# Two-layer hybrid attention network with routed expert layers

A Trainium2 kernel in Tile, and a series of changes to it. Each change is traced through the code, then its result is given.

The kernel runs two layers, each a mixer (`even` or `odd`) followed by `moe`, on a residual `h` that stays in SBUF. Weight chunks are loaded on the sync queue into a ring of 22 slots of tag `w`. The `Slots` class counts `live` and `reserve` so that `pump` starts a load only when the count leaves room, and `alloc` draws working tiles from the same ring. `Weights` splits each chunk into a high and a low part for three-product matmuls, and matmuls accumulate in PSUM tiles of tags `pa`, `pb` and `pc`. `moe` picks experts per token, gathers token rows by one-hot matmuls, runs eight groups of four experts (`qd`, `es`), and scatters the weighted results back; data dependencies, slot releases and `issue_after` edges order the engines.

## The inputs

The reference program's inputs, by name, type and shape:

~~~text
x: float32 [1, 256, 1024]
positions: int32 [1, 256]
hgrn_lb_logits: float32 [2, 512]
norm_mix: float32 [2, 1024]
norm_ffn: float32 [2, 1024]
even_w_in: float32 [1, 1024, 3592]
even_w_out: float32 [1, 1024, 1024]
fox_f_bias: float32 [1, 8]
hgrn_out_norm: float32 [1, 64]
fox_q_norm: float32 [1, 64]
fox_k_norm: float32 [1, 64]
odd_w_in: float32 [1, 1024, 3072]
odd_w_out: float32 [1, 1024, 1024]
diff_q_norm: float32 [1, 64]
diff_k_norm: float32 [1, 64]
diff_lambda_q1: float32 [1, 64]
diff_lambda_k1: float32 [1, 64]
diff_lambda_q2: float32 [1, 64]
diff_lambda_k2: float32 [1, 64]
diff_subln: float32 [1, 128]
moe_router_group: float32 [2, 1024, 4]
moe_router_expert: float32 [2, 4, 1024, 8]
moe_w_gate: float32 [2, 4, 8, 1024, 512]
moe_w_up: float32 [2, 4, 8, 1024, 512]
moe_w_down: float32 [2, 4, 8, 512, 1024]
~~~

## The kernel

This version passes the check below. Parts that the changes do not touch are left out, as marked.

~~~python
import math
from contextlib import ExitStack
import concourse.bass as bass
import concourse.tile as tile
from concourse import mybir
from concourse._compat import with_exitstack
F32 = mybir.dt.float32
F32R = mybir.dt.float32r
I32 = mybir.dt.int32
U32 = mybir.dt.uint32
AF = mybir.ActivationFunctionType
ALU = mybir.AluOpType
AX = mybir.AxisListType
PSUM = bass.MemoryType.PSUM
P = 128
D = 1024
S = 256
NT = S // P
KD = D // P
FE = 512
NE = 32
CAP = 32
NEXTRA = 2 * S // CAP
EPS = 1e-6
NEG = -1e30
LAMBDA_INIT = 0.8 - 0.6 * math.exp(-0.3)
SLOTS = 22
SPLIT = (5, 6)
RES0 = 11 + SPLIT[0]
RES1 = 8 + SPLIT[1]
C_ID, C_EPS, C_ONE, C_HP, C_KM, C_N0 = 0, 128, 129, 130, 132, 134
C_TRI, C_CM, C_LVL, C_SEL, C_IOTA, C_INV = 134, 262, 390, 582, 646, 902
C_E, C_G, C_PAD, C_SUM, C_N = 934, 966, 998, 1038, 1070
V_GM, V_GR, V_GF, V_LB, V_HG, V_SUB, V_LAM, V_FB = 0, 16, 32, 48, 56, 57, 58, 62
V_FQ, V_FK, V_DQ, V_DK, V_N = 70, 71, 72, 136, 200
def _pi2():
    out, rest = [6.28125], 2.0 * math.pi - 6.28125
    for q in (2.0 ** -17, 2.0 ** -27):
        out.append(math.floor(rest / q) * q)
        rest -= out[-1]
    return out + [rest]
PI2 = _pi2()
class Slots:
    def __init__(self, nc, pool, chunks, n, reserve):
        self.nc, self.pool, self.chunks, self.n = nc, pool, chunks, n
        self.live, self.reserve = 0, reserve
        self.issued, self.taken = [], 0
    def tile(self, dt=F32):
        return self.pool.tile([P, 2048], dt, name="w", tag="w", bufs=self.n)
    def alloc(self, dt=F32):
        assert self.reserve > 0
        self.reserve -= 1
        self.live += 1
        return self.tile(dt)
    def hold(self):
        t = self.alloc()
        self.nc.gpsimd.memset(t[:, 0:1], 0.0)
        return t
    def halves(self):
        t = self.hold()
        return t[:, 0:1024], t[:, 1024:2048]
    def free(self, n=1, keep=0):
        self.live -= n
        self.reserve += keep
        self.pump()
    def pump(self, most=1000):
        while most > 0 and self.live + self.reserve < self.n and len(self.issued) < len(self.chunks):
            src, k = self.chunks[len(self.issued)]
            w = self.tile().rearrange("p (k f) -> p k f", k=k)
            self.nc.sync.dma_start(out=w, in_=src)
            self.issued.append(w)
            self.live += 1
            most -= 1
    def take(self):
        self.taken += 1
        return self.issued[self.taken - 1]
class Banks:
    def __init__(self, a, b):
        self.t = (a, b)
    def __getitem__(self, i):
        return self.t[i[1]][i[0], i[2]]
@with_exitstack
def hybrid_kernel(ctx: ExitStack, tc: tile.TileContext, x, pos, vec, wr, wbf, const,
                  w_in0, w_out0, w_in1, w_out1, w_gate, w_up, w_down, out):
    nc = tc.nc
    V, A, G, T = nc.vector, nc.scalar, nc.gpsimd, nc.tensor
    cst = ctx.enter_context(tc.tile_pool(name="cst", bufs=1))
    ring = ctx.enter_context(tc.tile_pool(name="ring", bufs=SLOTS))
    sc = ctx.enter_context(tc.tile_pool(name="sc", bufs=2))
    ps = ctx.enter_context(tc.tile_pool(name="ps", bufs=2, space=PSUM))
    n_small = [0]
    def s2(shape):
        return sc.tile(shape, F32, name="s2", tag="s2", bufs=5)
    def sm(shape, dt=F32):
        n_small[0] += 1
        few = math.prod(shape[1:]) <= 8
        return sc.tile(shape, dt, name=f"sm{n_small[0]}", tag="few" if few else "sm", bufs=16 if few else 7)
    def pa(shape):
        return ps.tile(shape, F32, name="pa", tag="pa", bufs=4)
    def pb(shape):
        return ps.tile(shape, F32, name="pb", tag="pb", bufs=2)
    def pc():
        return Banks(*[ps.tile([P, 512], F32, name="pc", tag="pc", bufs=2) for _ in range(2)])
    h = cst.tile([P, NT, D], F32, name="h")
    ct = cst.tile([P, C_N], F32, name="ct")
    vt = cst.tile([P, V_N], F32, name="vt")
    posi = cst.tile([P, NT], I32, name="posi")
    wrt = cst.tile([P, KD, 40], F32, name="wrt")
    own = cst.tile([P, 512], F32, name="own")
    rope_t = own.rearrange("p (i t d) -> p i t d", i=4, t=NT)
    RB, bo = own[:, 0:S], own[:, S:S + P]
    wbt = own[:, 384:448].rearrange("p (k c) -> p k c", k=KD)
    RA = cst.tile([P, NT, NE], F32, name="RA")
    CW = cst.tile([P, NT, NE], F32, name="CW")
    tab = cst.tile([1, 2 * NEXTRA + 1], I32, name="tab")
    wbh = cst.tile([P, 2, KD, 8], F32R, name="wbh")
    rsm = cst.tile([P, NT], F32, name="rsm")
# ... lines 118 to 130 left out
    def cols(w, j):
        v = w.rearrange("(k p) f -> p k f", p=P)
        return [(v[:, 4 * a:4 * a + 4, 512 * j:512 * j + 512], 4) for a in range(2)]
    def cols_T(w, j):
        v = w.rearrange("(k p) f -> p k f", p=P)
        return [(v[:, :, 512 * j + 256 * a:512 * j + 256 * a + 256], 8) for a in range(2)]
    def rows(w, j):
        v = w.rearrange("(k p) c -> p k c", p=P)
        return [(v[:, 2 * j:2 * j + 2, :], 2)]
    gate_v = w_gate.rearrange("l g e (p k) f -> (l g e) p k f", k=KD)
    up_v = w_up.rearrange("l g e (p k) f -> (l g e) p k f", k=KD)
    down_v = w_down.rearrange("l g e (p k) f -> (l g e) p k f", k=4)
    def experts(l):
        r = []
        for e in range(NE):
            i = l * NE + e
            r += [(v[i][:, 4 * a:4 * a + 4, :], 4) for v in (gate_v, up_v) for a in range(2)]
            r += [(down_v[i][:, :, 512 * a:512 * a + 512], 4) for a in range(2)]
        return r
    chunks = cols_T(w_in0, 1) + cols_T(w_in0, 0)
    for j in (4, 5, 2, 6):
        chunks += cols(w_in0, j)
    chunks += cols_T(w_in0, 3)
    for j in (2, 3, 0, 1):
        chunks += rows(w_out0, j)
    chunks += experts(0)
    for j in (0, 2, 1, 3, 4, 5):
        chunks += cols(w_in1, j)
    for j in range(4):
        chunks += rows(w_out1, j)
    chunks += experts(1)
    R = Slots(nc, ring, chunks, SLOTS, RES0)
# ... lines 163 to 166 left out
    nc.sync.dma_start(out=posi, in_=pos)
    def router(l):
        nc.sync.dma_start(out=wrt, in_=wr[:, l])
        G.tensor_tensor(out=wrt, in0=wrt, in1=vt[:, V_GR + 8 * l:V_GR + 8 * l + 8].unsqueeze(2).broadcast_to([P, KD, 40]),
                        op=ALU.mult)
    router(0)
    R.pump()
    def rstd_of(dst, ssq, n):
        A.activation(out=dst, in_=ssq, func=AF.Ln, scale=1.0 / n, bias=eps)
        return A.activation(out=dst, in_=dst, func=AF.Exp, scale=-0.5)
    def transposed(gain):
        uh, ul = (R.alloc(F32R).rearrange("p (k s) -> p k s", k=KD) for _ in range(2))
        for t in range(NT):
            for n in range(2):
                pt = pb([P, 4, P])
                for k in range(4):
                    T.transpose(out=pt[:, k, :], in_=h[:, t, 512 * n + P * k:512 * n + P * k + P], identity=ident)
                d = (slice(None), slice(4 * n, 4 * n + 4), slice(t * P, (t + 1) * P))
                g = s2([P, 4, P])
                V.tensor_tensor(out=g, in0=pt, in1=gain[:, 4 * n:4 * n + 4].unsqueeze(2).broadcast_to([P, 4, P]),
                                op=ALU.mult)
                a = A.copy(out=uh[d], in_=g)
                v = V.tensor_tensor(out=ul[d], in0=g, in1=uh[d].bitcast(F32), op=ALU.subtract)
        return lambda k, a=0, b=S: (uh[:, k, a:b], ul[:, k, a:b]), a, v
    def norm_factors():
        for t in range(NT):
            ss = sm([P, 2])
            for n in range(2):
                c = slice(512 * n, 512 * n + 512)
                junk = s2([P, 512])
                A.activation(out=junk, in_=h[:, t, c], func=AF.Square, accum_out=ss[:, n:n + 1])
            rs = rsm[:, t:t + 1]
            V.tensor_tensor(out=rs, in0=ss[:, 0:1], in1=ss[:, 1:2], op=ALU.add)
            rstd_of(rs, rs, D)
    def mm3(out, lhsT, rhs, start, stop):
        T.matmul(out=out, lhsT=lhsT[0], rhs=rhs[0], start=start, stop=False)
        T.matmul(out=out, lhsT=lhsT[0], rhs=rhs[1], start=False, stop=False)
        return T.matmul(out=out, lhsT=lhsT[1], rhs=rhs[0], start=False, stop=stop)
    class Weights:
        def __init__(self, n, slots):
            self.n, self.free = n, slots
            self.ready, self.rest = [], []
            self.ahead()
        def ahead(self):
            while self.n > 0 and self.free > 0:
                self.n -= 1
                self.free -= 1
                last = len(self.rest) == 1
                if not last:
                    w = R.take()
                    k = w.shape[1]
                    self.rest = [w[:, :, i * P:i * P + P] if k == KD else w[:, i * k // 2:(i + 1) * k // 2, :]
                                 for i in range(2)]
                w = self.rest.pop(0)
                t = R.alloc(F32R)
                hi, lo = (t[:, 1024 * i:1024 * i + 1024].rearrange("p (k f) -> p k f", k=w.shape[1]) for i in range(2))
                A.copy(out=hi, in_=w)
                V.tensor_tensor(out=lo, in0=w, in1=hi.bitcast(F32), op=ALU.subtract)
                if last:
                    R.free(1)
                self.ready.append((hi, lo))
        def next(self):
            self.ahead()
            return self.ready.pop(0)
        def done(self):
            self.free += 1
            R.free(1, keep=1 if self.n > 0 else 0)
    def proj_tok(uT, W):
        pts = [pa([P, 512]) for _ in range(NT)]
        def part(t, k, w):
            W.last = mm3(pts[t], uT(k, t * P, (t + 1) * P), [x[:, k % 2, :] for x in w], k == 0, k == KD - 1)
        for b in range(2):
            w = W.next()
            for k in (2 * b, 2 * b + 1):
                for t in range(NT):
                    part(t, k, w)
            W.done()
        w = W.next(), W.next()
        for t in range(NT):
            for k in range(4, 8):
                part(t, k, w[k // 2 - 2])
                if t == 1 and k % 2 == 1:
                    W.done()
        return pts
    def proj_T(uT, W):
        pt = pa([P, 2, S])
        for m in range(2):
            hi, lo = W.next()
            for k in range(KD):
                mm3(pt[:, m, :], (hi[:, k, :], lo[:, k, :]), uT(k), k == 0, k == KD - 1)
            W.done()
        return pt
    def keep_busy(n):
        pt = pb([P, 512])
        for _ in range(n):
            last = T.matmul(out=pt, lhsT=ident, rhs=ct[:, 0:512], start=True, stop=True)
        return last
    def head_norm(pt, t):
        pv = pt.rearrange("p (n d) -> p n d", d=64)
        sq = s2([P, 8, 64])
        A.activation(out=sq, in_=pv, func=AF.Square, scale=rsm[:, t:t + 1])
        ss = sm([P, 8])
        V.tensor_reduce(out=ss, in_=sq, axis=AX.X, op=ALU.add)
        rs = sm([P, 8])
        rstd_of(rs, ss, 64)
        V.tensor_scalar(out=rs, in0=rs, scalar1=rsm[:, t:t + 1], scalar2=None, op0=ALU.mult)
        qn = s2([P, 8, 64])
        V.tensor_tensor(out=qn, in0=pv, in1=rs.unsqueeze(2).broadcast_to([P, 8, 64]), op=ALU.mult)
        return qn
    def transpose_heads(qn, dst, t, gain=None):
        pt = pb([P, 4, P])
        q2 = qn.rearrange("p n d -> p (n d)")
        for m in range(4):
            T.transpose(out=pt[:, m, :], in_=q2[:, m * P:(m + 1) * P], identity=ident)
        if gain is None:
            A.copy(out=dst[:, :, t * P:(t + 1) * P], in_=pt)
        else:
            A.mul(out=dst[:, :, t * P:(t + 1) * P], in_=pt, mul=gain)
    def scores(qT, kT, m, L, bias0, bias1):
# ... lines 286 to 308 left out
        return rc
    def p_transposed(probs, PT):
        pt = pc()
        for i, pr in enumerate(probs):
            for b in range(3):
                T.transpose(out=pt[:, i, b * P:(b + 1) * P], in_=pr[:, b * P:(b + 1) * P], identity=ident)
        A.copy(out=PT[:, 0, :], in_=pt[:, 0, 0:384])
        V.tensor_copy(out=PT[:, 1, :], in_=pt[:, 1, 0:384])
    def apply_probs(ot, v0, v1, p0, p1):
        n = range(len(ot))
        for i in n:
            T.matmul(out=ot[i][:, 0:P], lhsT=v0[i], rhs=p0[i][:, 0:P], start=True, stop=True)
        for i in n:
            T.matmul(out=ot[i][:, P:S], lhsT=v0[i], rhs=p0[i][:, P:S], start=True, stop=False)
        for i in n:
            T.matmul(out=ot[i][:, P:S], lhsT=v1[i], rhs=p1[i], start=False, stop=True)
    def maps():
        x = [R.hold() for _ in range(3)]
        PT = [w[:, 768 * i:768 * i + 768].rearrange("p (n c) -> p n c", n=2) for w in x[0:2] for i in range(2)]
        Ls = [[x[2][:, 384 * (2 * i + j):384 * (2 * i + j) + 384] for j in range(2)] for i in range(2)]
        Ls.append([w[:, 1536:1920] for w in x[0:2]])
        return PT, Ls
    class OutProj:
        def __init__(self, W):
            self.acc = [pc(), Banks(pa([P, 512]), pa([P, 512]))]
            self.W = W
        def mm(self, t, n, k, start, stop):
            o, w = self.o
            return mm3(self.acc[t][:, n, :], [a[:, k, t * P:(t + 1) * P] for a in o],
                       [a[:, 0, 512 * n:512 * n + 512] for a in w], start, stop)
        def block(self, o, k, start):
            self.o = o, self.W.next()
            for t in range(NT):
                for n in range(2):
                    self.mm(t, n, k, start, False)
            self.W.done()
        def first(self, o):
            for k in range(4):
                self.block(o, k, k == 0)
            R.free(1)
        def second(self, o):
            for k in range(2):
                self.block(o, k, False)
            self.w = [(o, self.W.next()) for _ in range(2)]
        def finish(self, t, n):
            for k in range(2):
                self.o = self.w[k]
                m = self.mm(t, n, 2 + k, False, k == 1)
            c = slice(512 * n, 512 * n + 512)
            V.tensor_tensor(out=h[:, t, c], in0=h[:, t, c], in1=self.acc[t][:, n, :], op=ALU.add)
            return m
        def done(self):
            for _ in range(2):
                self.W.done()
            R.free(1)
    def even():
        v4 = lambda a: a.rearrange("p (m t) -> p m t", m=4)
        uT, ia, iv = transposed(vt[:, V_GM:V_GM + 8])
        W = Weights(36, SPLIT[0])
        with tc.issue_after(ia.ins):
            norm_factors()
        pr = pb([P, S])
        for t in range(NT):
            T.matmul(out=pr[:, t * P:(t + 1) * P], lhsT=rsm[:, t:t + 1].broadcast_to([P, P]), rhs=ident, start=True,
                     stop=True)
        A.copy(out=RB, in_=pr)
        rb = RB.unsqueeze(1).broadcast_to([P, 2, S])
        lb = sm([P, 4])
        oml = sm([P, 4])
        m_ = sm([P, 4])
        e2 = sm([P, 2, 4])
        with tc.issue_after(ia.ins), tc.issue_after(iv.ins):
            lbl = vt[:, V_LB:V_LB + 8].rearrange("p (r m) -> p r m", r=2)
            V.tensor_tensor(out=m_, in0=lbl[:, 0, :], in1=lbl[:, 1, :], op=ALU.max)
# ... lines 383 to 387 left out
            V.tensor_scalar(out=oml, in0=lb, scalar1=-1.0, scalar2=1.0, op0=ALU.mult, op1=ALU.add)
            A.copy(out=wbh[:, 0], in_=wbt)
            V.tensor_tensor(out=wbh[:, 1], in0=wbt, in1=wbh[:, 0].bitcast(F32), op=ALU.subtract)
            for i in range(2):
                r = slice(64 * i, 64 * i + 64)
                V.tensor_copy(out=bo[r].rearrange("p (a b) -> p a b", a=2),
                              in_=hpc[r].unsqueeze(2).broadcast_to([64, 2, 64]))
        f_, B_ = R.halves()
        q_, Aq_ = R.halves()
        Ts, g_ = R.halves()
        STh = [v4(a) for a in R.halves()]
        S1_, va_ = R.halves()
        qT_, kT_ = R.halves()
        oa_ = Ts
        f, B, q, Aq, g, oa, qT, kT = (v4(a) for a in (f_, B_, q_, Aq_, g_, oa_, qT_, kT_))
        ST1 = S1_.rearrange("p (a m t) -> p a m t", a=2, m=4)
        D32 = s2([P, 2, 8, 32])
        for a in (D32, STh[0], STh[1], ST1):
            G.memset(a, 0.0)
        PT, Ls = maps()
        for m2 in range(2):
            c = slice(2 * m2, 2 * m2 + 2)
            V.tensor_tensor(out=f[:, c, :], in0=proj_T(uT, W), in1=rb, op=ALU.mult)
            A.activation(out=f[:, c, :], in_=f[:, c, :], func=AF.Sigmoid)
            for mm in (2 * m2, 2 * m2 + 1):
# ... lines 413 to 498 left out
        def level128():
            pt = pc()
            for m in range(4):
                for hp in range(2):
                    r = slice(64 * hp, 64 * hp + 64)
                    T.matmul(out=pt[:, hp, m * P:(m + 1) * P], lhsT=B[r, m, 0:P], rhs=Aq[r, m, P:S],
                             start=True, stop=True)
            for hp in range(2):
                A.copy(out=STh[hp][:, :, P:S], in_=pt[:, hp, :].rearrange("p (m x) -> p m x", m=4))
# ... lines 508 to 528 left out
        def softmax(m):
            L = Ls[m % 3]
# ... lines 531 to 552 left out
        oA, oB = (tuple(v4(a[:, 1024 * i:1024 * i + 1024]) for i in range(2)) for a in [R.alloc(F32R), R.alloc(F32R)])
        def pv(m, v, s0, s1):
            ot = pb([P, S])
            c = [slice((2 * m + hp) * 64, (2 * m + hp) * 64 + 64) for hp in range(2)]
            apply_probs([ot[64 * hp:64 * hp + 64] for hp in range(2)], [v[:, 0, i] for i in c], [v[:, 1, i] for i in c],
                        [s0(hp) for hp in range(2)], [s1(hp) for hp in range(2)])
            return ot
        for m in range(4):
            ot = pv(m, va, lambda hp: STh[hp][:, m, :], lambda hp: ST1[:, hp, m, :])
            sq = s2([P, S])
            A.activation(out=sq, in_=ot, func=AF.Square)
            pn = pb([P, S])
            T.matmul(out=pn, lhsT=bo, rhs=sq, start=True, stop=True)
            rs = s2([P, S])
            rstd_of(rs, pn, 64)
            V.scalar_tensor_tensor(out=oa[:, m, :], in0=ot, scalar=vt[:, V_HG:V_HG + 1], in1=rs, op0=ALU.mult,
                                   op1=ALU.mult)
        vb = qT_.rearrange("p (t c) -> p t c", t=NT)
        for t, pt in enumerate(proj_tok(uT, W)):
            A.mul(out=vb[:, t, :], in_=pt, mul=rsm[:, t:t + 1])
        R.free(2)
        for m in range(4):
            ot = pv(m, vb, lambda hp: PT[m][:, hp, 0:S], lambda hp: PT[m][:, hp, S:384])
            A.copy(out=oB[0][:, m, :], in_=ot)
            V.tensor_tensor(out=oB[1][:, m, :], in0=ot, in1=oB[0][:, m, :].bitcast(F32), op=ALU.subtract)
        for m2 in range(2):
            c = slice(2 * m2, 2 * m2 + 2)
            gc, oc = g[:, c, :], oa[:, c, :]
            V.tensor_tensor(out=gc, in0=proj_T(uT, W), in1=rb, op=ALU.mult)
            V.tensor_tensor(out=oc, in0=oc, in1=gc, op=ALU.mult)
            A.activation(out=gc, in_=gc, func=AF.Exp, scale=-1.0)
            A.activation(out=gc, in_=gc, func=AF.Ln, bias=one)
            A.activation(out=gc, in_=gc, func=AF.Exp, scale=-1.0)
            V.tensor_tensor(out=oc, in0=oc, in1=gc, op=ALU.mult)
            A.copy(out=oA[0][:, c, :], in_=oc)
            V.tensor_tensor(out=oA[1][:, c, :], in0=oc, in1=oA[0][:, c, :].bitcast(F32), op=ALU.subtract)
        R.free(6, keep=1)
        op = OutProj(W)
        op.first(oB)
        R.free(1)
        op.second(oA)
        return op
    def rope_tables():
        posf = sm([P, NT])
        V.tensor_copy(out=posf, in_=posi)
        ang = sm([P, NT, 32])
        V.tensor_tensor(out=ang, in0=ct[:, C_INV:C_INV + 32].unsqueeze(1).broadcast_to([P, NT, 32]),
                        in1=posf.unsqueeze(2).broadcast_to([P, NT, 32]), op=ALU.mult)
        turns = sm([P, NT, 32])
        V.tensor_scalar(out=turns, in0=ang, scalar1=1.0 / (2.0 * math.pi), scalar2=None, op0=ALU.mult)
        V.tensor_scalar(out=turns, in0=turns, scalar1=12582912.0, scalar2=None, op0=ALU.add)
        V.tensor_scalar(out=turns, in0=turns, scalar1=12582912.0, scalar2=None, op0=ALU.subtract)
        for c in PI2:
            V.scalar_tensor_tensor(out=ang, in0=turns, scalar=-c, in1=ang, op0=ALU.mult, op1=ALU.add)
        V.tensor_scalar(out=ang, in0=ang, scalar1=3.141592, scalar2=-3.141592, op0=ALU.min, op1=ALU.max)
        sin = sm([P, NT, 32])
        cos = sm([P, NT, 32])
        A.activation(out=sin, in_=ang, func=AF.Sin)
        A.activation(out=cos, in_=ang, func=AF.Sin, scale=0.5)
        V.tensor_tensor(out=cos, in0=cos, in1=cos, op=ALU.mult)
        V.tensor_scalar(out=cos, in0=cos, scalar1=-2.0, scalar2=1.0, op0=ALU.mult, op1=ALU.add)
        for i, (off, scale) in enumerate(((V_DQ, 0.125), (V_DK, 1.0))):
            gv = vt[:, off:off + 64].rearrange("p (a b) -> p a b", a=2).unsqueeze(1).broadcast_to([P, NT, 2, 32])
            for j, tr in enumerate((cos, sin)):
                dst = rope_t[:, 2 * i + j].rearrange("p t (a b) -> p t a b", a=2)
                G.tensor_tensor(out=dst, in0=gv, in1=tr.unsqueeze(2).broadcast_to([P, NT, 2, 32]), op=ALU.mult)
                if scale != 1.0:
                    G.tensor_scalar(out=dst, in0=dst, scalar1=scale, scalar2=None, op0=ALU.mult)
    def odd():
        uT, ia, _ = transposed(vt[:, V_GM + 8:V_GM + 16])
        W = Weights(32, SPLIT[1])
        with tc.issue_after(ia.ins):
            norm_factors()
        lamv = vt[0:64, V_LAM:V_LAM + 4].rearrange("p (a b) -> p a b", b=2)
        pr = sm([64, 2])
        V.tensor_tensor(out=pr, in0=lamv[:, :, 0], in1=lamv[:, :, 1], op=ALU.mult)
        pl = pb([P, 2])
        T.matmul(out=pl, lhsT=ct[0:64, C_ONE:C_ONE + 1].broadcast_to([64, P]), rhs=pr, start=True, stop=True)
        el = sm([P, 2])
        A.activation(out=el, in_=pl, func=AF.Exp)
        nlam = sm([P, 1])
        V.tensor_scalar(out=nlam, in0=el[:, 1:2], scalar1=el[:, 0:1], scalar2=-LAMBDA_INIT, op0=ALU.subtract,
                        op1=ALU.add)
        subl = sm([P, 1])
# ... lines 637 to 648 left out
        def rope(pt, i, t):
            qn = head_norm(pt, t)
            a = s2([P, 8, 2, 32])
            b = s2([P, 8, 2, 32])
            q4 = qn.rearrange("p n (a d) -> p n a d", a=2)
            cgt, sgt = (rope_t[:, 2 * i + j, t, :].unsqueeze(1).broadcast_to([P, 8, 64]) for j in range(2))
            V.tensor_tensor(out=a.rearrange("p n a d -> p n (a d)"), in0=qn, in1=cgt, op=ALU.mult)
            G.tensor_tensor(out=b.rearrange("p n a d -> p n (a d)"), in0=qn, in1=sgt, op=ALU.mult)
            V.tensor_tensor(out=q4[:, :, 0, :], in0=a[:, :, 0, :], in1=b[:, :, 1, :], op=ALU.subtract)
            V.tensor_tensor(out=q4[:, :, 1, :], in0=a[:, :, 1, :], in1=b[:, :, 0, :], op=ALU.add)
            return qn
        def soft(hd):
            L = Ls[hd % 3]
            rc = scores(qT[hd // 4], kT[hd // 4], hd % 4, L, lambda hp: kmf[:, 0:P], lambda hp: kmf[:, P:384])
            V.tensor_scalar(out=rc[:, 2:4], in0=rc[:, 2:4], scalar1=nlam, scalar2=None, op0=ALU.mult)
            for t in range(NT):
                c = slice(0, P) if t == 0 else slice(P, P + S)
                V.tensor_scalar(out=L[1][:, c], in0=L[1][:, c], scalar1=rc[:, 2 + t:3 + t], scalar2=None,
                                op0=ALU.mult)
                V.scalar_tensor_tensor(out=L[0][:, c], in0=L[0][:, c], scalar=rc[:, t:t + 1], in1=L[1][:, c],
                                       op0=ALU.mult, op1=ALU.add)
            return L[0]
# ... lines 671 to 688 left out
        def heads_in(half, i):
            for t, pt in enumerate(proj_tok(uT, W)):
                transpose_heads(rope(pt, i, t), (qT, kT)[i][half], t)
        def values(half):
            for t, pt in enumerate(proj_tok(uT, W)):
                A.mul(out=vv[half][:, t, :], in_=pt, mul=rsm[:, t:t + 1])
        def probs(pair, step, *args):
            p = [soft(2 * pair), soft(2 * pair + 1)]
            step(*args)
            with tc.issue_after(W.last.ins):
                p_transposed(p, PT[pair])
# ... lines 700 to 719 left out
    def moe(l, op):
# ... lines 721 to 724 left out
        OH = sc.tile([P, NT, 4, CAP], F32, name="OH", tag="OH", bufs=1)
# ... lines 726 to 728 left out
        def turn(t, n):
# ... lines 730 to 735 left out
            if (t, n) == (1, 1):
                V.tensor_tensor_reduce(out=junk, in0=h[:, t, c], in1=h[:, t, c], scale=1.0, scalar=0.0, op0=ALU.mult,
                                       op1=ALU.add, accum_out=ss[t][:, n:n + 1])
            else:
                with tc.issue_after(a.ins):
                    A.activation(out=junk, in_=h[:, t, c], func=AF.Square, accum_out=ss[t][:, n:n + 1])
            if n == 1:
                rs = rsm[:, t:t + 1]
                V.tensor_tensor(out=rs, in0=ss[t][:, 0:1], in1=ss[t][:, 1:2], op=ALU.add)
                rstd_of(rs, rs, D)
            return last
        pls = []
        def logits(t, n):
            if n == 0:
                pls.append(pa([P, 40]))
            for k in range(4 * n, 4 * n + 4):
                last = T.matmul(out=pls[t], lhsT=hT[:, t, k, :], rhs=wrt[:, k, :], start=k == 0, stop=k == KD - 1)
            return last
        def choose(t, pl):
            lg = sm([P, 40])
            V.scalar_tensor_tensor(out=lg, in0=pl, scalar=rsm[:, t:t + 1], in1=ct[:, C_PAD:C_PAD + 40], op0=ALU.mult, op1=ALU.add)
            gv = sm([P, 8])
            gi = sm([P, 8], U32)
            gf = sm([P, 1])
            V.max(out=gv, in_=lg[:, 0:8])
            V.max_index(out=gi, in_max=gv, in_values=lg[:, 0:8])
            V.tensor_copy(out=gf, in_=gi[:, 0:1])
            el = sm([P, NE])
            V.tensor_scalar(out=el, in0=ct[:, C_G:C_G + NE], scalar1=gf, scalar2=NEG, op0=ALU.not_equal, op1=ALU.mult)
            V.tensor_tensor(out=el, in0=el, in1=lg[:, 8:40], op=ALU.add)
# ... lines 766 to 770 left out
            V.tensor_copy(out=ef, in_=ei[:, 0:2])
            o1 = sm([P, NE])
            V.tensor_scalar(out=o1, in0=Er, scalar1=ef[:, 0:1], scalar2=None, op0=ALU.is_equal)
            V.scalar_tensor_tensor(out=Am[:, t, :], in0=Er, scalar=ef[:, 1:2], in1=o1, op0=ALU.is_equal, op1=ALU.add)
            return lg, gv, ev, ef, o1
        def rank(t):
            pr = pa([P, NE])
            if t > 0:
                T.matmul(out=pr, lhsT=one.broadcast_to([P, P]), rhs=Am[:, 0, :], start=True, stop=False)
            T.matmul(out=pr, lhsT=tri, rhs=Am[:, t, :], start=t == 0, stop=True)
            V.tensor_tensor(out=RA[:, t, :], in0=pr, in1=Am[:, t, :], op=ALU.mult)
            slots_of(t, 0)
        def weigh(t, lg, gv, ev, ef, o1):
            ge = sm([P, 4])
            sg = sm([P, 1])
            V.tensor_scalar(out=ge, in0=lg[:, 0:4], scalar1=gv[:, 0:1], scalar2=None, op0=ALU.subtract)
            A.activation(out=ge, in_=ge, func=AF.Exp, accum_out=sg)
            w2 = sm([P, 2])
            V.tensor_tensor(out=w2[:, 1:2], in0=ev[:, 1:2], in1=ev[:, 0:1], op=ALU.subtract)
            A.activation(out=w2[:, 1:2], in_=w2[:, 1:2], func=AF.Exp)
            V.tensor_scalar(out=w2[:, 0:1], in0=w2[:, 1:2], scalar1=1.0, scalar2=sg, op0=ALU.add, op1=ALU.mult)
            V.reciprocal(out=w2[:, 0:1], in_=w2[:, 0:1])
            V.tensor_tensor(out=w2[:, 1:2], in0=w2[:, 1:2], in1=w2[:, 0:1], op=ALU.mult)
            V.tensor_scalar(out=CW[:, t, :], in0=Er, scalar1=ef[:, 1:2], scalar2=w2[:, 1:2], op0=ALU.is_equal,
                            op1=ALU.mult)
            V.scalar_tensor_tensor(out=CW[:, t, :], in0=o1, scalar=w2[:, 0:1], in1=CW[:, t, :], op0=ALU.mult,
                                   op1=ALU.add)
        def slots_of(t, qd):
            V.tensor_tensor(out=OH[:, t], in0=RA[:, t, 4 * qd:4 * qd + 4].unsqueeze(2).broadcast_to([P, 4, CAP]),
                            in1=ct[:, C_IOTA:C_IOTA + CAP].unsqueeze(1).broadcast_to([P, 4, CAP]), op=ALU.is_equal)
        def count():
            pn = pb([NE, 2])
            for t in range(NT):
                T.matmul(out=pn[:, 0:1], lhsT=Am[:, t, :], rhs=one, start=t == 0, stop=t == NT - 1)
            cnt = sm([NE, 1])
            V.tensor_copy(out=cnt, in_=pn[:, 0:1])
            more = sm([NE, S // CAP])
            V.tensor_scalar(out=more, in0=ct[0:NE, C_IOTA + CAP - 1:C_IOTA + S:CAP], scalar1=cnt, scalar2=None,
                            op0=ALU.is_lt)
            xe = sm([NE, 1])
            V.tensor_reduce(out=xe, in_=more, axis=AX.X, op=ALU.add)
            T.matmul(out=pn[:, 1:2], lhsT=tri[0:NE, 0:NE], rhs=xe, start=True, stop=True)
            cs = sm([NE, 1])
            V.tensor_copy(out=cs, in_=pn[:, 1:2])
            past = sm([NE, NEXTRA])
            V.tensor_scalar(out=past, in0=ct[0:NE, C_IOTA:C_IOTA + NEXTRA], scalar1=cs, scalar2=None, op0=ALU.is_gt)
            px = pb([1, 64])
            T.matmul(out=px[:, 0:NEXTRA], lhsT=ct[0:NE, C_ONE:C_ONE + 1], rhs=past, start=True, stop=True)
            T.matmul(out=px[:, NEXTRA:2 * NEXTRA], lhsT=xe, rhs=past, start=True, stop=True)
            T.matmul(out=px[:, 2 * NEXTRA:2 * NEXTRA + 1], lhsT=ct[0:NE, C_ONE:C_ONE + 1], rhs=xe, start=True,
                     stop=True)
            tabf = sm([1, 2 * NEXTRA + 1])
            V.tensor_copy(out=tabf, in_=px[:, 0:2 * NEXTRA + 1])
            off = tabf[:, NEXTRA:2 * NEXTRA]
            V.tensor_tensor(out=off, in0=ct[0:1, C_IOTA:C_IOTA + NEXTRA], in1=off, op=ALU.subtract)
            V.tensor_scalar(out=off, in0=off, scalar1=float(CAP), scalar2=None, op0=ALU.mult)
            V.tensor_copy(out=tab, in_=tabf)
        gb = gain.unsqueeze(2)
        def buffers(qd):
            w = work[qd % 2]
            return w[:, 0:1024].rearrange("p (k s) -> p k s", k=KD), w[:, 1024:2048]
        def chosen(qd):
            og = s2([P, NT, 4 * CAP])
            for t in range(NT):
                if qd > 0:
                    slots_of(t, qd)
                v = V.tensor_scalar(out=og[:, t, :], in0=OH[:, t].rearrange("p e s -> p (e s)"),
                                    scalar1=rsm[:, t:t + 1], scalar2=None, op0=ALU.mult)
            return og, v
        def inputs(xg, og, n):
            pt = pb([P, 4, P])
            for k in range(4):
                for t in range(NT):
                    T.matmul(out=pt[:, k, :], lhsT=hk[:, t, 4 * n + k, :], rhs=og[:, t, :], start=t == 0,
                             stop=t == NT - 1)
            V.tensor_tensor(out=xg[:, 4 * n:4 * n + 4, :], in0=pt, in1=gb[:, 4 * n:4 * n + 4].broadcast_to([P, 4, P]),
                            op=ALU.mult)
        def gather(qd):
            xg = buffers(qd)[0]
            og, _ = chosen(qd)
            for n in range(2):
                inputs(xg, og, n)
            return xg
        def scatter_rows(qd):
            Sm = s2([P, S])
            pt = pb([P, S])
            for t in range(NT):
                ow = s2([P, 4, 32])
                G.tensor_tensor(out=ow, in0=OH[:, t],
                                in1=CW[:, t, 4 * qd:4 * qd + 4].unsqueeze(2).broadcast_to([P, 4, CAP]), op=ALU.mult)
                T.transpose(out=pt[:, t * P:(t + 1) * P], in_=ow.rearrange("p e s -> p (e s)"), identity=ident)
            A.copy(out=Sm, in_=pt)
            return Sm
        silu = [None]
        def hidden(*gp):
            tp = pb([P, 4, 64])
            for i, g in enumerate(gp):
                gs = s2([P, 4, P])
                A.copy(out=gs, in_=g.rearrange("p (f k) -> p k f", k=4))
                c, r = (slice(0, 64), sel) if len(gp) == 1 else (slice(32 * i, 32 * i + 32), ct[:, C_SUM:C_SUM + 32])
                for k in range(4):
                    T.matmul(out=tp[:, k, c], lhsT=gs[:, k, :], rhs=r, start=True, stop=True)
            hid = sc.tile([P, 4, 32], F32, name="hid", tag="hid", bufs=2)
            silu[0] = A.activation(out=hid, in_=tp[:, :, 0:32], func=AF.Silu)
            V.tensor_tensor(out=hid, in0=hid, in1=tp[:, :, 32:64], op=ALU.mult)
            return hid
# ... lines 877 to 926 left out
        for step, t, n in ((op.finish, 0, 1), (turn, 0, 0), (op.finish, 1, 0), (turn, 0, 1), (logits, 0, 0),
                           (op.finish, 1, 1), (turn, 1, 0), (logits, 0, 1), (logits, 1, 0), (turn, 1, 1),
                           (lambda t, n: keep_busy(1), 1, 1), (logits, 1, 1), (lambda t, n: keep_busy(3), 1, 1)):
            with tc.issue_after(last.ins):
                last = step(t, n)
        op.done()
        picks = [choose(t, pls[t]) for t in range(NT)]
        with tc.issue_after(last.ins):
            for t in range(NT):
                rank(t)
        def first():
            xg = buffers(0)[0]
            og, v = chosen(0)
            gp = [pa([P, 512]) for _ in range(2)]
            w = [R.take() for _ in range(4)]
            for n in range(2):
                inputs(xg, og, n)
                for x_ in range(2):
                    for k in range(4):
                        gi = T.matmul(out=gp[x_][32 * k:32 * k + 32, :], lhsT=xg[:, 4 * n + k, 0:CAP],
                                      rhs=w[2 * x_ + n][:, k, :], start=n == 0, stop=n == 1, tile_position=(0, 32 * k))
                    R.free(1)
            with tc.issue_after(gi.ins), tc.issue_after(v.ins):
                for t in range(NT):
                    weigh(t, *picks[t])
                count()
                return xg, scatter_rows(0), gp
        xg, Sm, gp0 = first()
        y = [pc(), Banks(pa([P, 512]), pa([P, 512]))]
        def scatter(qd, ys, n):
            for t in range(NT):
                T.matmul(out=y[t][:, n, :], lhsT=Sm[:, t * P:(t + 1) * P], rhs=ys[:, n * 512:(n + 1) * 512],
                         start=qd == 0, stop=qd == 7)
        def finish_y(n):
            for t in range(NT):
                c = slice(n * 512, (n + 1) * 512)
                V.tensor_tensor(out=h[:, t, c], in0=h[:, t, c], in1=y[t][:, n, :], op=ALU.add)
                if l == 1:
                    nc.sync.dma_start(out=out[t * P:(t + 1) * P, c], in_=h[:, t, c])
        spare = 0
        for qd in range(8):
# ... lines 968 to 975 left out
            for es in range(4):
                last = qd == 7 and es == 3
                if qd == 0 and es == 0:
                    hid = hidden(*gp0)
                else:
                    w = [R.take() for _ in range(4)]
                    gp = pa([P, 512])
                    for kk in range(4):
                        for j in range(4):
                            T.matmul(out=gp[32 * j:32 * j + 32, :], lhsT=xg[:, 4 * (j % 2) + kk, 32 * es:32 * es + 32],
                                     rhs=w[j][:, kk, :], start=kk == 0, stop=kk == 3, tile_position=(0, 32 * j))
                    R.free(4, keep=min(spare, 4))
                    spare -= min(spare, 4)
                    hid = hidden(gp)
                if l == 0 and qd == 0 and es == 0:
                    with tc.issue_after(silu[0].ins):
                        rope_tables()
                    router(1)
                w = [R.take() for _ in range(2)]
                dp = pa([P, 256])
                def down(js):
                    for k in range(4):
                        for j in js:
                            T.matmul(out=dp[32 * j:32 * j + 32, :], lhsT=hid[:, k, :],
                                     rhs=w[j // 2][:, k, 256 * (j % 2):256 * (j % 2) + 256], start=k == 0, stop=k == 3,
                                     tile_position=(0, 32 * j))
                    for j in js:
                        (V.tensor_copy if j % 2 else A.copy)(out=ys[32 * es:32 * es + 32, 256 * j:256 * j + 256],
                                                             in_=dp[32 * j:32 * j + 32, :])
                if not last:
                    down(range(4))
                    R.free(2, keep=1 if qd == 0 and es == 0 else 0)
                else:
                    for n in range(2):
                        down((2 * n, 2 * n + 1))
                        scatter(qd, ys, n)
                        finish_y(n)
                    R.free(2)
                if es == 2 and qd == 0:
                    work.append(R.alloc())
                if es == 2 and qd < 7:
                    nxt = gather(qd + 1), scatter_rows(qd + 1)
            if qd < 7:
                for n in range(2):
                    scatter(qd, ys, n)
                xg, Sm = nxt
        R.free(2, keep=2 if l == 0 else 0)
        if l == 0:
            with tc.issue_after(silu[0].ins):
                A.preload_act_table_set(SET6)
    for l, mixer in enumerate((even, odd)):
# ... lines 1027 to 1054 left out
def _layout(inp):
# ... lines 1056 to 1063 left out
    v[:, V_HG] = np.tile(g("hgrn_out_norm")[0], 2)
# ... lines 1065 to 1068 left out
    v[:, V_FQ] = np.tile(g("fox_q_norm")[0], 2)
    v[:, V_FK] = np.tile(g("fox_k_norm")[0], 2)
# ... lines 1071 to 1087 left out
def kernel(**inputs):
# ... lines 1089 to 1093 left out
    args = [nc.dram_tensor(k, a.shape, mybir.dt.from_np(a.dtype), kind="ExternalInput").ap()
            for k, a in arrays.items()]
    out = nc.dram_tensor("out", (S, D), F32, kind="ExternalOutput").ap()
# ... lines 1097 to 1101 left out
~~~

## The check

Each version is built for the chip and then run in the instruction-level simulator with its race detector on. The run must end, and the outputs must be finite and agree with the reference within bounds. A version can fail by a data race (a PSUM bank conflict among them), a semaphore race, a deadlock, NaN or inf, wrong values, a read of memory that it has not written, or a refusal by the build. The simulator fills memory that was never written with NaN and refuses most reads of bytes that still belong to an earlier tile. Tile gives a tile its slot at its first write; tiles of one tag take their slots in the order in which the code first writes them, while other ready work may be reordered; a deadlock over slots is found when the kernel is built.

## Change 1, to the kernel above

~~~diff
--- before.py
+++ after.py
@@ -834,9 +834,9 @@
             for t in range(NT):
                 if qd > 0:
                     slots_of(t, qd)
-                v = V.tensor_scalar(out=og[:, t, :], in0=OH[:, t].rearrange("p e s -> p (e s)"),
-                                    scalar1=rsm[:, t:t + 1], scalar2=None, op0=ALU.mult)
-            return og, v
+                V.tensor_scalar(out=og[:, t, :], in0=OH[:, t].rearrange("p e s -> p (e s)"),
+                                scalar1=rsm[:, t:t + 1], scalar2=None, op0=ALU.mult)
+            return og
         def inputs(xg, og, n):
             pt = pb([P, 4, P])
             for k in range(4):
@@ -847,7 +847,7 @@
                             op=ALU.mult)
         def gather(qd):
             xg = buffers(qd)[0]
-            og, _ = chosen(qd)
+            og = chosen(qd)
             for n in range(2):
                 inputs(xg, og, n)
             return xg
@@ -936,22 +936,18 @@
                 rank(t)
         def first():
             xg = buffers(0)[0]
-            og, v = chosen(0)
+            og = chosen(0)
             gp = [pa([P, 512]) for _ in range(2)]
             w = [R.take() for _ in range(4)]
             for n in range(2):
                 inputs(xg, og, n)
                 for x_ in range(2):
                     for k in range(4):
-                        gi = T.matmul(out=gp[x_][32 * k:32 * k + 32, :], lhsT=xg[:, 4 * n + k, 0:CAP],
-                                      rhs=w[2 * x_ + n][:, k, :], start=n == 0, stop=n == 1, tile_position=(0, 32 * k))
+                        T.matmul(out=gp[x_][32 * k:32 * k + 32, :], lhsT=xg[:, 4 * n + k, 0:CAP],
+                                 rhs=w[2 * x_ + n][:, k, :], start=n == 0, stop=n == 1, tile_position=(0, 32 * k))
                     R.free(1)
-            with tc.issue_after(gi.ins), tc.issue_after(v.ins):
-                for t in range(NT):
-                    weigh(t, *picks[t])
-                count()
-                return xg, scatter_rows(0), gp
-        xg, Sm, gp0 = first()
+            return xg, gp
+        xg, gp0 = first()
         y = [pc(), Banks(pa([P, 512]), pa([P, 512]))]
         def scatter(qd, ys, n):
             for t in range(NT):
@@ -987,24 +983,30 @@
                     R.free(4, keep=min(spare, 4))
                     spare -= min(spare, 4)
                     hid = hidden(gp)
-                if l == 0 and qd == 0 and es == 0:
-                    with tc.issue_after(silu[0].ins):
-                        rope_tables()
-                    router(1)
                 w = [R.take() for _ in range(2)]
                 dp = pa([P, 256])
                 def down(js):
                     for k in range(4):
                         for j in js:
-                            T.matmul(out=dp[32 * j:32 * j + 32, :], lhsT=hid[:, k, :],
-                                     rhs=w[j // 2][:, k, 256 * (j % 2):256 * (j % 2) + 256], start=k == 0, stop=k == 3,
-                                     tile_position=(0, 32 * j))
+                            m = T.matmul(out=dp[32 * j:32 * j + 32, :], lhsT=hid[:, k, :],
+                                         rhs=w[j // 2][:, k, 256 * (j % 2):256 * (j % 2) + 256], start=k == 0,
+                                         stop=k == 3, tile_position=(0, 32 * j))
                     for j in js:
                         (V.tensor_copy if j % 2 else A.copy)(out=ys[32 * es:32 * es + 32, 256 * j:256 * j + 256],
                                                              in_=dp[32 * j:32 * j + 32, :])
+                    return m
                 if not last:
-                    down(range(4))
+                    m = down(range(4))
                     R.free(2, keep=1 if qd == 0 and es == 0 else 0)
+                if qd == 0 and es == 0:
+                    with tc.issue_after(m.ins), tc.issue_after(silu[0].ins):
+                        for t in range(NT):
+                            weigh(t, *picks[t])
+                        count()
+                        Sm = scatter_rows(0)
+                        if l == 0:
+                            rope_tables()
+                            router(1)
                 else:
                     for n in range(2):
                         down((2 * n, 2 * n + 1))
~~~

The change moves `weigh`, `count` and `scatter_rows(0)` from `first`, together with `rope_tables` and `router(1)`, into a `qd == 0 and es == 0` block placed after `down`. Two things are to be checked: whether the `else:` holding `scatter`, `finish_y` and `R.free(2)` runs only when `last` is true, and whether the `picks` tiles keep their `sm` and `few` slots until `weigh` reads them.

The `else:` now stands under `if qd == 0 and es == 0:`, and the `if not last:` above it is already closed. Its body therefore runs in 31 of the 32 passes. In 30 of these `last` is false, so `down(range(4))` and an `R.free(2, ...)` have already run, and the pass makes eight frees against six `R.take` calls. The `picks` tiles keep their slots: `rank`, `first`, `hidden` and `down` call no `sm`, so requests keep their order.

`pump` trusts `live`. Layer 0 reads 18 + 192 = 210 chunks, but the chunk frees reach 270, so loads well past chunk 232 are emitted inside `moe(0)`. Once layer 0's tiles have drained, chunks 210 to 231 fill all 22 slots of tag `w`, and the next load waits.

Chunk 210 is first read in `odd` by `A.copy(out=hi, in_=w)`, into an `R.alloc` tile of the same tag, first written after that load. The load needs the slot, and the slot needs the load. The repeated `scatter` and `finish_y` would also spoil `h`, but slots are settled at build.

Verdict: it deadlocks.

Result: the version deadlocked.

~~~text
DeadlockException: Deadlock detected!
Tile w_4754 (needed by I-4755, InstDMACopy from kernel.py::70) is waiting for a slot of tag 'w' (without tag= or offset=, a tile's tag is its name) of pool 'ring' (bufs=22); all of that tag's slots are held by w_4472, w_4474, w_4493, w_4495, w_4497, w_4499, w_4532, w_4534, w_4564, w_4566, w_4619, w_4621, w_4623, w_4625, w_4658, w_4660, w_4690, w_4692, w_4715, w_4717, w_4719, w_4721.
If the tiles on a line above must be live at the same time, raise bufs= for their tag or give some of them another tag.
  line 1099, in kernel: with tile.TileContext(nc) as tc:
~~~

## Change 2, to the kernel above

~~~diff
--- before.py
+++ after.py
@@ -99,6 +99,8 @@
         return ps.tile(shape, F32, name="pa", tag="pa", bufs=4)
     def pb(shape):
         return ps.tile(shape, F32, name="pb", tag="pb", bufs=2)
+    def pc1(shape):
+        return ps.tile(shape, F32, name="pc", tag="pc", bufs=2)
     def pc():
         return Banks(*[ps.tile([P, 512], F32, name="pc", tag="pc", bufs=2) for _ in range(2)])
     h = cst.tile([P, NT, D], F32, name="h")
@@ -151,7 +153,7 @@
     for j in (4, 5, 2, 6):
         chunks += cols(w_in0, j)
     chunks += cols_T(w_in0, 3)
-    for j in (2, 3, 0, 1):
+    for j in range(4):
         chunks += rows(w_out0, j)
     chunks += experts(0)
     for j in (0, 2, 1, 3, 4, 5):
@@ -330,7 +332,7 @@
         return PT, Ls
     class OutProj:
         def __init__(self, W):
-            self.acc = [pc(), Banks(pa([P, 512]), pa([P, 512]))]
+            self.acc = [Banks(pa([P, 512]), pa([P, 512])) for _ in range(NT)]
             self.W = W
         def mm(self, t, n, k, start, stop):
             o, w = self.o
@@ -747,7 +749,7 @@
         pls = []
         def logits(t, n):
             if n == 0:
-                pls.append(pa([P, 40]))
+                pls.append(pc1([P, 40]))
             for k in range(4 * n, 4 * n + 4):
                 last = T.matmul(out=pls[t], lhsT=hT[:, t, k, :], rhs=wrt[:, k, :], start=k == 0, stop=k == KD - 1)
             return last
@@ -774,7 +776,7 @@
             V.scalar_tensor_tensor(out=Am[:, t, :], in0=Er, scalar=ef[:, 1:2], in1=o1, op0=ALU.is_equal, op1=ALU.add)
             return lg, gv, ev, ef, o1
         def rank(t):
-            pr = pa([P, NE])
+            pr = pc1([P, NE])
             if t > 0:
                 T.matmul(out=pr, lhsT=one.broadcast_to([P, P]), rhs=Am[:, 0, :], start=True, stop=False)
             T.matmul(out=pr, lhsT=tri, rhs=Am[:, t, :], start=t == 0, stop=True)
@@ -834,9 +836,9 @@
             for t in range(NT):
                 if qd > 0:
                     slots_of(t, qd)
-                v = V.tensor_scalar(out=og[:, t, :], in0=OH[:, t].rearrange("p e s -> p (e s)"),
-                                    scalar1=rsm[:, t:t + 1], scalar2=None, op0=ALU.mult)
-            return og, v
+                V.tensor_scalar(out=og[:, t, :], in0=OH[:, t].rearrange("p e s -> p (e s)"),
+                                scalar1=rsm[:, t:t + 1], scalar2=None, op0=ALU.mult)
+            return og
         def inputs(xg, og, n):
             pt = pb([P, 4, P])
             for k in range(4):
@@ -847,7 +849,7 @@
                             op=ALU.mult)
         def gather(qd):
             xg = buffers(qd)[0]
-            og, _ = chosen(qd)
+            og = chosen(qd)
             for n in range(2):
                 inputs(xg, og, n)
             return xg
@@ -936,22 +938,18 @@
                 rank(t)
         def first():
             xg = buffers(0)[0]
-            og, v = chosen(0)
+            og = chosen(0)
             gp = [pa([P, 512]) for _ in range(2)]
             w = [R.take() for _ in range(4)]
             for n in range(2):
                 inputs(xg, og, n)
                 for x_ in range(2):
                     for k in range(4):
-                        gi = T.matmul(out=gp[x_][32 * k:32 * k + 32, :], lhsT=xg[:, 4 * n + k, 0:CAP],
-                                      rhs=w[2 * x_ + n][:, k, :], start=n == 0, stop=n == 1, tile_position=(0, 32 * k))
+                        T.matmul(out=gp[x_][32 * k:32 * k + 32, :], lhsT=xg[:, 4 * n + k, 0:CAP],
+                                 rhs=w[2 * x_ + n][:, k, :], start=n == 0, stop=n == 1, tile_position=(0, 32 * k))
                     R.free(1)
-            with tc.issue_after(gi.ins), tc.issue_after(v.ins):
-                for t in range(NT):
-                    weigh(t, *picks[t])
-                count()
-                return xg, scatter_rows(0), gp
-        xg, Sm, gp0 = first()
+            return xg, gp
+        xg, gp0 = first()
         y = [pc(), Banks(pa([P, 512]), pa([P, 512]))]
         def scatter(qd, ys, n):
             for t in range(NT):
@@ -987,23 +985,20 @@
                     R.free(4, keep=min(spare, 4))
                     spare -= min(spare, 4)
                     hid = hidden(gp)
-                if l == 0 and qd == 0 and es == 0:
-                    with tc.issue_after(silu[0].ins):
-                        rope_tables()
-                    router(1)
                 w = [R.take() for _ in range(2)]
                 dp = pa([P, 256])
                 def down(js):
                     for k in range(4):
                         for j in js:
-                            T.matmul(out=dp[32 * j:32 * j + 32, :], lhsT=hid[:, k, :],
-                                     rhs=w[j // 2][:, k, 256 * (j % 2):256 * (j % 2) + 256], start=k == 0, stop=k == 3,
-                                     tile_position=(0, 32 * j))
+                            m = T.matmul(out=dp[32 * j:32 * j + 32, :], lhsT=hid[:, k, :],
+                                         rhs=w[j // 2][:, k, 256 * (j % 2):256 * (j % 2) + 256], start=k == 0,
+                                         stop=k == 3, tile_position=(0, 32 * j))
                     for j in js:
                         (V.tensor_copy if j % 2 else A.copy)(out=ys[32 * es:32 * es + 32, 256 * j:256 * j + 256],
                                                              in_=dp[32 * j:32 * j + 32, :])
+                    return m
                 if not last:
-                    down(range(4))
+                    m = down(range(4))
                     R.free(2, keep=1 if qd == 0 and es == 0 else 0)
                 else:
                     for n in range(2):
@@ -1011,6 +1006,15 @@
                         scatter(qd, ys, n)
                         finish_y(n)
                     R.free(2)
+                if qd == 0 and es == 0:
+                    with tc.issue_after(m.ins), tc.issue_after(silu[0].ins):
+                        for t in range(NT):
+                            weigh(t, *picks[t])
+                        count()
+                        Sm = scatter_rows(0)
+                        if l == 0:
+                            rope_tables()
+                            router(1)
                 if es == 2 and qd == 0:
                     work.append(R.alloc())
                 if es == 2 and qd < 7:
~~~

The change moves `OutProj` accumulators to `pa` and `logits` and `rank` to `pc`, loads `w_out0` rows in order 0 to 3, and runs `weigh`, `count`, `scatter_rows(0)`, `rope_tables` and `router(1)` after `down`. Two things are to be checked: whether the four `pa` slots free up in code order, and whether each `w_out0` chunk taken meets its matching rows of `oB` or `oA`.

`OutProj` now asks for `Banks(pa([P, 512]), pa([P, 512]))` twice: four tiles against `bufs=4`. In the printed lines of `even` the `pa` tiles before them come from `proj_tok` and `proj_T`, and the lines that read those stand before `op = OutProj(W)`. While the accumulators wait for `finish`, `logits` draws from `pc1`; `rank`, which also draws from `pc1`, and `gp` in `first` are written after the last `op.finish`. The slots free up in code order.

`chunks` lists 14 chunks of `w_in0` first, so chunks 14 to 17 are `w_out0`, and `rows(w, j)` holds row blocks 2j and 2j + 1. `op.first(oB)` runs `block` for `k` 0 to 3 and uses up chunks 14 and 15; `op.second(oA)` gets 16 and 17.

The order `(2, 3, 0, 1)` gave `oB` row blocks 4 to 7 and `oA` blocks 0 to 3. Under `range(4)` the calls stay, but `oB` meets blocks 0 to 3 and `oA` blocks 4 to 7. The shapes agree, so the build accepts it. `finish` adds the wrong product to all of `h`, from which the router and the second layer work on.

Verdict: it gives wrong values.

Result: the version gave wrong values.

~~~text
output 0 (1, 256, 1024): relative error 1.062e+00 (under 2e-2 is asked for); farthest at (0, 17, 683): 3.9902241230010986 for -4.173412322998047
~~~

## Change 3, to the kernel above

~~~diff
--- before.py
+++ after.py
@@ -25,9 +25,9 @@
 NEG = -1e30
 LAMBDA_INIT = 0.8 - 0.6 * math.exp(-0.3)
 SLOTS = 22
-SPLIT = (5, 6)
-RES0 = 11 + SPLIT[0]
-RES1 = 8 + SPLIT[1]
+AHEAD = (2, 3)
+RES0 = 13 + 2 * AHEAD[0]
+RES1 = 10 + 2 * AHEAD[1]
 C_ID, C_EPS, C_ONE, C_HP, C_KM, C_N0 = 0, 128, 129, 130, 132, 134
 C_TRI, C_CM, C_LVL, C_SEL, C_IOTA, C_INV = 134, 262, 390, 582, 646, 902
 C_E, C_G, C_PAD, C_SUM, C_N = 934, 966, 998, 1038, 1070
@@ -211,50 +211,39 @@
             while self.n > 0 and self.free > 0:
                 self.n -= 1
                 self.free -= 1
-                last = len(self.rest) == 1
-                if not last:
-                    w = R.take()
-                    k = w.shape[1]
-                    self.rest = [w[:, :, i * P:i * P + P] if k == KD else w[:, i * k // 2:(i + 1) * k // 2, :]
-                                 for i in range(2)]
-                w = self.rest.pop(0)
-                t = R.alloc(F32R)
-                hi, lo = (t[:, 1024 * i:1024 * i + 1024].rearrange("p (k f) -> p k f", k=w.shape[1]) for i in range(2))
-                A.copy(out=hi, in_=w)
-                V.tensor_tensor(out=lo, in0=w, in1=hi.bitcast(F32), op=ALU.subtract)
-                if last:
-                    R.free(1)
+                w = R.take()
+                k = w.shape[1]
+                hi, lo = (R.alloc(F32R).rearrange("p (k f) -> p k f", k=k) for _ in range(2))
+                for i in range(2):
+                    c = slice(i * k // 2, (i + 1) * k // 2)
+                    A.copy(out=hi[:, c], in_=w[:, c])
+                    V.tensor_tensor(out=lo[:, c], in0=w[:, c], in1=hi[:, c].bitcast(F32), op=ALU.subtract)
+                R.free(1)
                 self.ready.append((hi, lo))
         def next(self):
             self.ahead()
             return self.ready.pop(0)
         def done(self):
             self.free += 1
-            R.free(1, keep=1 if self.n > 0 else 0)
+            R.free(2, keep=2 if self.n > 0 else 0)
     def proj_tok(uT, W):
         pts = [pa([P, 512]) for _ in range(NT)]
-        def part(t, k, w):
-            W.last = mm3(pts[t], uT(k, t * P, (t + 1) * P), [x[:, k % 2, :] for x in w], k == 0, k == KD - 1)
-        for b in range(2):
-            w = W.next()
-            for k in (2 * b, 2 * b + 1):
-                for t in range(NT):
-                    part(t, k, w)
+        for a in range(2):
+            hi, lo = W.next()
+            for t in range(NT):
+                for k in range(4):
+                    W.last = mm3(pts[t], uT(4 * a + k, t * P, (t + 1) * P), (hi[:, k, :], lo[:, k, :]), a + k == 0,
+                        a == 1 and k == 3)
             W.done()
-        w = W.next(), W.next()
-        for t in range(NT):
-            for k in range(4, 8):
-                part(t, k, w[k // 2 - 2])
-                if t == 1 and k % 2 == 1:
-                    W.done()
         return pts
     def proj_T(uT, W):
         pt = pa([P, 2, S])
+        hi, lo = W.next()
         for m in range(2):
-            hi, lo = W.next()
+            c = slice(m * P, m * P + P)
             for k in range(KD):
-                mm3(pt[:, m, :], (hi[:, k, :], lo[:, k, :]), uT(k), k == 0, k == KD - 1)
-            W.done()
+                mm3(pt[:, m, :], (hi[:, k, c], lo[:, k, c]), uT(k), k == 0, k == KD - 1)
+        W.done()
         return pt
     def keep_busy(n):
         pt = pb([P, 512])
@@ -332,39 +321,36 @@
         def __init__(self, W):
             self.acc = [pc(), Banks(pa([P, 512]), pa([P, 512]))]
             self.W = W
-        def mm(self, t, n, k, start, stop):
-            o, w = self.o
+        def mm(self, t, n, o, w, k, start, stop):
             return mm3(self.acc[t][:, n, :], [a[:, k, t * P:(t + 1) * P] for a in o],
-                       [a[:, 0, 512 * n:512 * n + 512] for a in w], start, stop)
-        def block(self, o, k, start):
-            self.o = o, self.W.next()
+                [a[:, k % 2, 512 * n:512 * n + 512] for a in w], start, stop)
+        def piece(self, o, a, start):
+            w = self.W.next()
             for t in range(NT):
                 for n in range(2):
-                    self.mm(t, n, k, start, False)
+                    for k in range(2):
+                        self.mm(t, n, o, w, 2 * a + k, start and k == 0, False)
             self.W.done()
         def first(self, o):
-            for k in range(4):
-                self.block(o, k, k == 0)
+            self.piece(o, 0, True)
+            self.piece(o, 1, False)
             R.free(1)
         def second(self, o):
-            for k in range(2):
-                self.block(o, k, False)
-            self.w = [(o, self.W.next()) for _ in range(2)]
+            self.piece(o, 0, False)
+            self.o, self.w = o, self.W.next()
         def finish(self, t, n):
             for k in range(2):
-                self.o = self.w[k]
-                m = self.mm(t, n, 2 + k, False, k == 1)
+                m = self.mm(t, n, self.o, self.w, 2 + k, False, k == 1)
             c = slice(512 * n, 512 * n + 512)
             V.tensor_tensor(out=h[:, t, c], in0=h[:, t, c], in1=self.acc[t][:, n, :], op=ALU.add)
             return m
         def done(self):
-            for _ in range(2):
-                self.W.done()
+            self.W.done()
             R.free(1)
     def even():
         v4 = lambda a: a.rearrange("p (m t) -> p m t", m=4)
         uT, ia, iv = transposed(vt[:, V_GM:V_GM + 8])
-        W = Weights(36, SPLIT[0])
+        W = Weights(18, AHEAD[0])
         with tc.issue_after(ia.ins):
             norm_factors()
         pr = pb([P, S])
@@ -620,7 +606,7 @@
                     G.tensor_scalar(out=dst, in0=dst, scalar1=scale, scalar2=None, op0=ALU.mult)
     def odd():
         uT, ia, _ = transposed(vt[:, V_GM + 8:V_GM + 16])
-        W = Weights(32, SPLIT[1])
+        W = Weights(16, AHEAD[1])
         with tc.issue_after(ia.ins):
             norm_factors()
         lamv = vt[0:64, V_LAM:V_LAM + 4].rearrange("p (a b) -> p a b", b=2)
~~~

The change makes `Weights` split a whole chunk into two ring tiles, `hi` and `lo`, and reshapes `proj_tok`, `proj_T`, `OutProj`, `RES0` and `RES1` to match. Two things are to be checked: whether `RES0` and `RES1` cover every `R.alloc` while `R.take` still finds an issued chunk, and whether each accumulation in `proj_tok` and `piece` starts and stops exactly once.

In the kernel above, `RES0` and `RES1` give `Weights` five and six tiles and leave 11 and 8 for the other `alloc` calls. Now `Weights` holds at most two pairs in `even` and three in `odd`, four and six tiles, and `done` returns two with `keep=2` while chunks remain. `RES0` = 17 and `RES1` = 16 leave 13 and 10 for those same calls, so `assert self.reserve > 0` holds. The first printed `R.pump()` brings the issued chunks to 22 - 17 = 5, and every `R.take()` in `ahead` is followed by `R.free(1)`, which pumps another. `even` uses six chunks in `proj_T`, eight in `proj_tok` and four in `OutProj`: 18.

The Trainium skill's PSUM page says that a group's first matmul clears the written bits of its whole bank on the 32-partition quadrants it writes, so a bank must take no second start on those quadrants while its group is open. In `proj_tok`, `pts[t]` is one bank; `a + k == 0` holds once per `t`, and so does `a == 1 and k == 3`. `piece(o, 0, True)` starts each of the four `acc` banks at `k == 0` only, the later pieces pass `False`, and `finish` stops each at its second `k`.

Verdict: it passes the check.

Result: the version passed the check.

## Change 4, to the kernel above

~~~diff
--- before.py
+++ after.py
@@ -834,9 +834,9 @@
             for t in range(NT):
                 if qd > 0:
                     slots_of(t, qd)
-                v = V.tensor_scalar(out=og[:, t, :], in0=OH[:, t].rearrange("p e s -> p (e s)"),
-                                    scalar1=rsm[:, t:t + 1], scalar2=None, op0=ALU.mult)
-            return og, v
+                V.tensor_scalar(out=og[:, t, :], in0=OH[:, t].rearrange("p e s -> p (e s)"),
+                                scalar1=rsm[:, t:t + 1], scalar2=None, op0=ALU.mult)
+            return og
         def inputs(xg, og, n):
             pt = pb([P, 4, P])
             for k in range(4):
@@ -847,7 +847,7 @@
                             op=ALU.mult)
         def gather(qd):
             xg = buffers(qd)[0]
-            og, _ = chosen(qd)
+            og = chosen(qd)
             for n in range(2):
                 inputs(xg, og, n)
             return xg
@@ -936,22 +936,18 @@
                 rank(t)
         def first():
             xg = buffers(0)[0]
-            og, v = chosen(0)
+            og = chosen(0)
             gp = [pa([P, 512]) for _ in range(2)]
             w = [R.take() for _ in range(4)]
             for n in range(2):
                 inputs(xg, og, n)
                 for x_ in range(2):
                     for k in range(4):
-                        gi = T.matmul(out=gp[x_][32 * k:32 * k + 32, :], lhsT=xg[:, 4 * n + k, 0:CAP],
-                                      rhs=w[2 * x_ + n][:, k, :], start=n == 0, stop=n == 1, tile_position=(0, 32 * k))
+                        T.matmul(out=gp[x_][32 * k:32 * k + 32, :], lhsT=xg[:, 4 * n + k, 0:CAP],
+                                 rhs=w[2 * x_ + n][:, k, :], start=n == 0, stop=n == 1, tile_position=(0, 32 * k))
                     R.free(1)
-            with tc.issue_after(gi.ins), tc.issue_after(v.ins):
-                for t in range(NT):
-                    weigh(t, *picks[t])
-                count()
-                return xg, scatter_rows(0), gp
-        xg, Sm, gp0 = first()
+            return xg, gp
+        xg, gp0 = first()
         y = [pc(), Banks(pa([P, 512]), pa([P, 512]))]
         def scatter(qd, ys, n):
             for t in range(NT):
@@ -987,23 +983,20 @@
                     R.free(4, keep=min(spare, 4))
                     spare -= min(spare, 4)
                     hid = hidden(gp)
-                if l == 0 and qd == 0 and es == 0:
-                    with tc.issue_after(silu[0].ins):
-                        rope_tables()
-                    router(1)
                 w = [R.take() for _ in range(2)]
                 dp = pa([P, 256])
                 def down(js):
                     for k in range(4):
                         for j in js:
-                            T.matmul(out=dp[32 * j:32 * j + 32, :], lhsT=hid[:, k, :],
-                                     rhs=w[j // 2][:, k, 256 * (j % 2):256 * (j % 2) + 256], start=k == 0, stop=k == 3,
-                                     tile_position=(0, 32 * j))
+                            m = T.matmul(out=dp[32 * j:32 * j + 32, :], lhsT=hid[:, k, :],
+                                         rhs=w[j // 2][:, k, 256 * (j % 2):256 * (j % 2) + 256], start=k == 0,
+                                         stop=k == 3, tile_position=(0, 32 * j))
                     for j in js:
                         (V.tensor_copy if j % 2 else A.copy)(out=ys[32 * es:32 * es + 32, 256 * j:256 * j + 256],
                                                              in_=dp[32 * j:32 * j + 32, :])
+                    return m
                 if not last:
-                    down(range(4))
+                    m = down(range(4))
                     R.free(2, keep=1 if qd == 0 and es == 0 else 0)
                 else:
                     for n in range(2):
@@ -1011,6 +1004,15 @@
                         scatter(qd, ys, n)
                         finish_y(n)
                     R.free(2)
+                if qd == 0 and es == 0:
+                    with tc.issue_after(m.ins), tc.issue_after(silu[0].ins):
+                        for t in range(NT):
+                            weigh(t, *picks[t])
+                        count()
+                        Sm = scatter_rows(0)
+                        if l == 0:
+                            rope_tables()
+                            router(1)
                 if es == 2 and qd == 0:
                     work.append(R.alloc())
                 if es == 2 and qd < 7:
~~~

The change moves `weigh`, `count` and `scatter_rows(0)` from `first`, together with `rope_tables` and `router(1)`, to a block after the first `down` and its `if not last` branches. Two things are to be checked: whether `CW`, `Sm` and `tab` are written before their first readers, and whether the `picks` tiles can hold their `sm` and `few` slots until `weigh` without a cyclic wait.

`weigh` writes `CW[:, t, :]` for both `t`, and `scatter_rows(0)`, two lines further on in the same block, reads it. `scatter_rows(1)` reads `CW` at `es == 2`. `Sm` is bound in that block, at `es` 0, while `scatter(0, ...)` reads it after the `es` loop. `count` ends with `V.tensor_copy(out=tab, in_=tabf)` in the first of the 32 passes, and no printed line reads `tab`. `rope_tables` and `router(1)` fill `rope_t` and `wrt` for layer 1. The `else:` stays with `if not last:`, so frees stay at six per six takes.

`rank`, `first`, `hidden` and `down` call no `sm`, so tags `sm` and `few` are still requested in the order `choose`, `weigh`, `count`, `rope_tables`, and the `picks` tiles delay nothing on the way.

At `qd` 0 and `es` 0 `last` is false, so `m` is bound. The edges put the block's TensorE work behind `m` and its ScalarE work behind `silu[0]`. Those two need `gp0`, `hid` and `w`, none of which depends on `CW`, `Sm` or `tab`. Every edge points one way, and no circle closes.

Verdict: it passes the check.

Result: the version passed the check.

## Change 5, on top of change 3

~~~diff
--- before.py
+++ after.py
@@ -203,9 +203,8 @@
         T.matmul(out=out, lhsT=lhsT[0], rhs=rhs[1], start=False, stop=False)
         return T.matmul(out=out, lhsT=lhsT[1], rhs=rhs[0], start=False, stop=stop)
     class Weights:
-        def __init__(self, n, slots):
-            self.n, self.free = n, slots
-            self.ready, self.rest = [], []
+        def __init__(self, n, ahead):
+            self.n, self.ready, self.free = n, [], 1 + ahead
             self.ahead()
         def ahead(self):
             while self.n > 0 and self.free > 0:
@@ -973,18 +972,14 @@
                     R.free(4, keep=min(spare, 4))
                     spare -= min(spare, 4)
                     hid = hidden(gp)
-                if l == 0 and qd == 0 and es == 0:
-                    with tc.issue_after(silu[0].ins):
-                        rope_tables()
-                    router(1)
                 w = [R.take() for _ in range(2)]
                 dp = pa([P, 256])
                 def down(js):
                     for k in range(4):
                         for j in js:
-                            T.matmul(out=dp[32 * j:32 * j + 32, :], lhsT=hid[:, k, :],
-                                     rhs=w[j // 2][:, k, 256 * (j % 2):256 * (j % 2) + 256], start=k == 0, stop=k == 3,
-                                     tile_position=(0, 32 * j))
+                            m = T.matmul(out=dp[32 * j:32 * j + 32, :], lhsT=hid[:, k, :],
+                                         rhs=w[j // 2][:, k, 256 * (j % 2):256 * (j % 2) + 256], start=k == 0,
+                                         stop=k == 3, tile_position=(0, 32 * j))
                     for j in js:
                         (V.tensor_copy if j % 2 else A.copy)(out=ys[32 * es:32 * es + 32, 256 * j:256 * j + 256],
                                                              in_=dp[32 * j:32 * j + 32, :])
~~~

The change starts `Weights.free` at `1 + ahead`, removes the `rope_tables` and `router(1)` calls before `down`, and binds the matmul in `down` to `m`. Two things are to be checked: whether `1 + ahead` pairs of tiles fit the slots reserved by `RES0` and `RES1`, and whether `rope_t` and `wrt` hold the second layer's data before `rope` and `logits` read them.

`Weights` now starts with three pairs in `even` and four in `odd`, six and eight ring tiles. `RES0` = 17 and `RES1` = 16 leave 11 and 8 for the other `alloc` calls, the shares that the kernel above gives them, and the five chunks of the first `R.pump()` cover the three taken at once. This place holds.

`rope_t` views `own` with column 128·i + 64·t + d, and `rope_tables` fills it through `dst`. The diff deletes the call of `rope_tables` and of `router(1)`; the new `m` in `down` is only bound. In `even`, `own` carries `RB` in columns 0 to 255, `bo` in 256 to 383 and `wbt` in 384 to 447. Columns 448 to 511 belong to `rope_t[:, 3, 1, :]` alone.

In `odd`, `heads_in(half, 1)` reaches `rope(pt, 1, 1)`, whose `sgt` is that slice, and the `G.tensor_tensor` into `b` reads 64 columns without a writer. Earlier slices hold leftovers of `even`, wrong but written, so they do not stop the run. `wrt` keeps layer 0's router too, but the next `logits` comes in `moe(1)`, after `odd`.

Verdict: it reads memory that it has not written, or goes out of bounds.

Result: the version read memory that it had not written, or went out of bounds.

~~~text
RuntimeError: Attempt to read data for sbuf tensor own_72 (id: 11) accessed memory that's uninitialized
~~~
